# A change to a kernel

A Trainium2 kernel in Tile. Each change is traced through the code before it is run; then its result is given, and at the end why.

## The inputs

From the reference program:

~~~python
D_MODEL = 1024
BATCH = 1
SEQ = 128
DEPTH = 1
DEC_BATCH = 1
DEC_SEQ = 512
PAST_LEN = 128
GRID_W = 64
NA_HEADS = 8
HEAD_DIM = 64
NA_WIDTH = NA_HEADS * HEAD_DIM
WIN_R = 8
WIN_C = 16
ROPE_BASE = 10000.0
DN_HEADS = 8
DN_DK = 64
DN_DV = 64
DN_QK_WIDTH = DN_HEADS * DN_DK
DN_V_WIDTH = DN_HEADS * DN_DV
DN_CONV_CH = 2 * DN_QK_WIDTH + DN_V_WIDTH
CONV_W = 5
CHUNK = 64
D_FF = 4 * D_MODEL
N_MOD = 6
EPS = 1e-6
NEG_INF = -1e30
IN_SIZES = (NA_WIDTH, NA_WIDTH, NA_WIDTH, DN_CONV_CH, 2 * DN_HEADS, 2 * DN_HEADS, DN_V_WIDTH, D_MODEL, D_MODEL)
IN_COLS = 3 * NA_WIDTH + DN_CONV_CH + 4 * DN_HEADS + DN_V_WIDTH + 2 * D_MODEL
kernel_name = 'neighbourhood_deltanet_flow_step'
_drawn_inputs = setup_inputs
def setup_inputs(seed: int = 0) -> dict:
    key = jax.random.key(seed)
    ks = jax.random.split(key, 24)
    f32 = jnp.float32
    def nrm(k, shape, s):
        return jax.random.normal(k, shape, f32) * s
    dt = jnp.exp(jax.random.uniform(ks[16], (DEPTH, 2, DN_HEADS), f32, math.log(1e-3), math.log(1e-1)))
    return {
        'x_prompt': nrm(ks[0], (BATCH, SEQ, D_MODEL), 1.0),
        'x_sample': nrm(ks[1], (DEC_BATCH, DEC_SEQ, D_MODEL), 1.0),
        'c': nrm(ks[2], (DEC_BATCH, D_MODEL), 1.0),
        'cache_na_k': nrm(ks[3], (DEC_BATCH, DEPTH, NA_HEADS, PAST_LEN, HEAD_DIM), 1.0),
        'cache_na_v': nrm(ks[4], (DEC_BATCH, DEPTH, NA_HEADS, PAST_LEN, HEAD_DIM), 1.0),
        'state_delta': nrm(ks[5], (DEC_BATCH, DEPTH, 2, DN_HEADS, DN_DK, DN_DV), DN_DK ** -0.5),
        'c_ctx': nrm(ks[6], (D_MODEL,), 1.0),
        'w_ada': nrm(ks[7], (DEPTH, D_MODEL, N_MOD * D_MODEL), 0.5 * D_MODEL ** -0.5),
        'b_ada': nrm(ks[8], (DEPTH, N_MOD * D_MODEL), 0.02),
        'norm_pre1': 1.0 + nrm(ks[9], (DEPTH, D_MODEL), 0.05),
        'norm_post1': 1.0 + nrm(ks[10], (DEPTH, D_MODEL), 0.05),
        'norm_pre2': 1.0 + nrm(ks[11], (DEPTH, D_MODEL), 0.05),
        'norm_post2': 1.0 + nrm(ks[12], (DEPTH, D_MODEL), 0.05),
        'w_in': nrm(ks[13], (DEPTH, D_MODEL, IN_COLS), D_MODEL ** -0.5),
        'conv_w': nrm(ks[14], (DEPTH, CONV_W, DN_CONV_CH), CONV_W ** -0.5),
        'a_log': jnp.log(jax.random.uniform(ks[15], (DEPTH, 2, DN_HEADS), f32, 1.0, 16.0)),
        'dt_bias': dt + jnp.log(-jnp.expm1(-dt)),
        'dn_norm': 1.0 + nrm(ks[17], (DEPTH, DN_DV), 0.05),
        'na_rpb': nrm(ks[18], (DEPTH, NA_HEADS, 2 * WIN_R - 1, 2 * WIN_C - 1), 0.02),
        'w_ao': nrm(ks[19], (DEPTH, NA_WIDTH, D_MODEL), NA_WIDTH ** -0.5),
        'w_do': nrm(ks[20], (DEPTH, DN_V_WIDTH, D_MODEL), DN_V_WIDTH ** -0.5),
        'w_out': nrm(ks[21], (DEPTH, D_MODEL, D_MODEL), D_MODEL ** -0.5),
        'w_ff1': nrm(ks[22], (DEPTH, D_MODEL, D_FF), D_MODEL ** -0.5),
        'w_ff2': nrm(ks[23], (DEPTH, D_FF, D_MODEL), D_FF ** -0.5),
    }
def setup_inputs(seed=0):
    import zlib
    import numpy as np
    out = dict(_drawn_inputs(seed))
    spreads = {}
    factors = {'norm_post1': 3.523,
     'norm_pre2': 3.638,
     'norm_post2': 4.072,
     'dn_norm': 3.936,
     'na_rpb': 200.0,
     'cache_na_k': 2.699}
    for name, (base, spread) in spreads.items():
        noise = np.random.default_rng([zlib.crc32(name.encode()), seed]).standard_normal(out[name].shape)
        drawn = base * np.exp(spread * noise) if base else spread * noise
        out[name] = __import__('jax').numpy.asarray(drawn.astype(out[name].dtype))
    for name, factor in factors.items():
        out[name] = (out[name] * factor).astype(out[name].dtype)
    return out
~~~

## The kernel

This version passes the check below. Parts that the changes do not touch are left out, as marked.

~~~python
from contextlib import ExitStack
import numpy as np
import concourse.bass as bass
import concourse.tile as tile
from concourse import mybir
from concourse._compat import with_exitstack
F32 = mybir.dt.float32
F32R = mybir.dt.float32r
BF16 = mybir.dt.bfloat16
I32 = mybir.dt.int32
AF = mybir.ActivationFunctionType
ALU = mybir.AluOpType
AX = mybir.AxisListType
PSUM = bass.MemoryType.PSUM
P = 128
D = 1024
KT = 8
T = 640
HP = 4
EPS = 1e-6
NEG = -1e30
TILES = [(0, 128), (128, 128), (256, 128), (384, 128), (512, 128)]
HALVES = [(0, 320), (320, 320)]
FILL = ("qv", "vqmqmqmqmqmqmqmgmgagagagagagagaggagggggg")
PAIRS = [(0, 0), (1, 4), (2, 3), (3, 2), (4, 1)]
_CW = {}
def _const_arrays():
    p = np.arange(128)
    loc = p % 64
    same = (p[:, None] // 64) == (p[None, :] // 64)
# ... lines 31 to 54 left out
    res = []
    for i, parts in enumerate(packs):
# ... lines 57 to 72 left out
    for half, pp in ((0, pos // 64), (1, pos % 64)):
# ... lines 74 to 81 left out
def body(ctx: ExitStack, tc: tile.TileContext, I, O, dbg=None):
    nc = tc.nc
    dbg = dbg or {}
    V, S, G, PE = nc.vector, nc.scalar, nc.gpsimd, nc.tensor
# ... lines 86 to 88 left out
    cpool = ctx.enter_context(tc.tile_pool(name="cpool", bufs=1))
    wpool = ctx.enter_context(tc.tile_pool(name="wpool", bufs=4))
    pp = ctx.enter_context(tc.tile_pool(name="pp", bufs=2, space=PSUM))
    def ps_mm():
        return pp.tile([P, 512], F32, tag="mm", name="ps_mm", bufs=2)
    def ps_tp():
        return pp.tile([P, 512], F32, tag="tp", name="ps_tp", bufs=2)
    def ps_tb():
        return pp.tile([P, 512], F32, tag="tb", name="ps_tb", bufs=1)
# ... lines 98 to 105 left out
    def C(n):
        i, o, w = _CW[n]
        return cst[i][:, o : o + w]
# ... lines 109 to 115 left out
    def newton_rsqrt(pool, x, n, tag, post=1.0):
        y = pool.tile([P, n], F32, tag=tag + "y", name=tag + "y")
        t = pool.tile([P, n], F32, tag=tag + "t", name=tag + "t")
        i = pool.tile([P, n], I32, tag=tag + "i", name=tag + "i")
        V.tensor_scalar(i, x.bitcast(I32), 1, None, op0=ALU.logical_shift_right)
        V.tensor_scalar(y.bitcast(I32), i, -1.0, float(0x5F3759DF), op0=ALU.mult, op1=ALU.add)
        for it in range(3):
            V.scalar_tensor_tensor(t, y, -0.5, y, op0=ALU.mult, op1=ALU.mult)
            V.tensor_tensor(t, t, x, op=ALU.mult)
            V.scalar_tensor_tensor(y, t, 1.5, y, op0=ALU.add, op1=ALU.mult)
        if post != 1.0:
            V.tensor_scalar(y, y, post, None, op0=ALU.mult)
        return y
# ... lines 129 to 131 left out
    raw3 = [None, 0]
    def load_raw(src, pool=None, tag="raw"):
        if raw3[0] and tag == "raw":
            raw3[1] += 1
            if raw3[1] % 3 == 0:
                pool, tag = (raw3[0], 1), "raw3"
        pool = pool or (rawp if tag == "raw" else (wpool, 4))
        raw = pool[0].tile([P, 1024], F32, tag=tag, name="raw", bufs=pool[1])
        with tc.issue_after(behind[0]) if behind else ExitStack():
            lastd[0] = nc.sync.dma_start(raw, src).ins
        return raw
    def split(raw, kt, n, pool=None, eng=V):
        pool = pool or wpool
        hi = pool.tile([P, 1024], F32R, tag="whi", name="whi")
        lo = pool.tile([P, 1024], F32R, tag="wlo", name="wlo")
        S.copy(hi, raw)
        eng.tensor_tensor(lo, raw, hi.bitcast(F32), op=ALU.subtract)
        return [x.rearrange("p (k n) -> p k n", k=kt) for x in (hi, lo)]
    def load_w(src, kt, n, pool=None, eng=V):
        return split(load_raw(src), kt, n, pool, eng)
    def load_tok(src, n, pool=None):
        kt = 1024 // n
        res = []
        for i in range(src.shape[-1] // 1024):
            hi, lo = load_w(src[:, i * 1024 : i * 1024 + 1024], kt, n, pool)
            res += [(hi[:, j], lo[:, j]) for j in range(kt)]
        return res
    def mm3(out, pairs):
        n = len(pairs)
        for i, (ah, al, bh, bl) in enumerate(pairs):
            PE.matmul(out, ah, bh, start=(i == 0), stop=False)
            PE.matmul(out, ah, bl, start=False, stop=False)
            PE.matmul(out, al, bh, start=False, stop=(i == n - 1))
    csl = cpool.tile([P, KT, 32], F32, tag="csl", name="csl")
    b_ada = cpool.tile([P, 48], F32, tag="b_ada", name="b_ada")
    npre = cpool.tile([P, 16], F32, tag="npre", name="npre")
    mod1 = cpool.tile([P, 2, 8, 2], F32, tag="mod1", name="mod1")
    mod2 = cpool.tile([P, 2, 8, 2], F32, tag="mod2", name="mod2")
    g_d = tc.dram_tile([2, 2, D], F32, name="g_d")
    with tc.tile_pool(name="small0", bufs=1) as sp0:
        c2 = sp0.tile([P, 16], F32, tag="c2", name="c2")
        nc.scalar.dma_start(c2, I["c2"])
        nc.scalar.dma_start(b_ada, I["b_ada_c"])
        nc.scalar.dma_start(npre, I["norm_pre_c"])
        th0 = sp0.tile([P, 16], F32, tag="th0", name="th0")
        S.activation(th0, c2, AF.Tanh, scale=0.5)
        V.memset(csl, 0.0)
# ... lines 179 to 186 stand in the diff
            PE.matmul(ps[32 * g : 32 * g + 32, :256], csl[:, k, :], raws[k // 4][:, g, :],
                      start=(k < 4), stop=(k >= 4), tile_position=(0, 32 * g))
        rows = pool.tile([P, 256], F32, tag="gth", name="adarow", bufs=3)
        S.copy(rows, ps[:, :256])
        return rows
    def ada_cols(rows, kk, dst, bcol, nsel, pool):
        pc = ps_mm()
        for i in range(2):
            PE.matmul(pc[:, 2 * i : 2 * i + 2], rows[:, i * 128 : i * 128 + 128], C("sel"), start=True, stop=True)
        V.tensor_scalar(dst[:, 0, kk], pc[:, 0:2], b_ada[:, bcol + kk : bcol + kk + 1], None, op0=ALU.add)
# ... lines 197 to 208 stand in the diff
    def gate_bcast(which, pool):
        gB = pool.tile([P, 2, D], F32, tag="gB", name="gB", bufs=1)
        for r in range(2):
            nc.scalar.dma_start(gB[:, r], g_d[which, r : r + 1, :].to_broadcast([P, D]))
        return gB
    hctx = ExitStack()
    hpool = hctx.enter_context(tc.tile_pool(name="hpool", bufs=1))
    hhi = hpool.tile([P, KT, T], F32R, tag="hhi", name="hhi")
    hlo = hpool.tile([P, KT, T], F32R, tag="hlo", name="hlo")
    gctx = ExitStack()
    gp = gctx.enter_context(tc.tile_pool(name="gp", bufs=3, side="right", reuse_waits="tile"))
    rctx = ExitStack()
    tk = rctx.enter_context(tc.tile_pool(name="tk", bufs=1))
    ba = tk.tile([P, 5, 32], F32, tag="ba", name="ba")
    kqS = tk.tile([P, 2, HP, 644], F32, tag="kqS", name="kqS")
    kt = tk.tile([P, 5, 512], F32, tag="kt", name="kt")
# ... lines 225 to 229 left out
    SX = tk.tile([P, 10, 5, 8], F32, tag="SX", name="SX")
    rq2 = tk.tile([P, 10, 8], F32, tag="rq2", name="rq2")
    z_d = tc.dram_tile([P, 5, 512], F32, name="z_d")
    qk_d = tc.dram_tile([HP, 2, P, T], F32, name="qk_d")
    v_d = tc.dram_tile([5, P, 512], F32, name="v_d")
    vs_d = tc.dram_tile([2, 5, P, 512], F32, name="vs_d")
# ... lines 236 to 238 left out
    cv = cvx.enter_context(tc.tile_pool(name="cv", bufs=1, side="right", reuse_waits="tile"))
# ... lines 240 to 245 left out
    with tc.tile_pool(name="xp", bufs=1, side="right") as xp:
        xh = [kqS.rearrange("p i a c -> p (i a c)")[:, i * 2560 : i * 2560 + 2560].rearrange("p (t c) -> p t c", t=5)
              for i in range(2)]
        xT1 = kt.rearrange("p t c -> p (t c)").rearrange("p (k c) -> p k c", k=4)
        xT = [xa[k // 2][:, k % 2] for k in range(4)] + [xT1[:, k] for k in range(4)]
        rawp[:] = [xp, 6]
        with tc.manual_schedule(engines={mybir.EngineType.SP}):
# ... lines 253 to 280 left out
            for kk in range(KT + AHEAD):
# ... lines 282 to 292 left out
                for r, sl in ((0, slice(0, 128)), (1, slice(128, 640))):
                    S.activation(hhi[:, k, sl], xT[k][:, sl], AF.Identity,
                                 scale=mod1[:, 1, k, r : r + 1], bias=mod1[:, 0, k, r : r + 1])
# ... lines 296 to 298 left out
                for t in range(5):
                    a, w = TILES[t]
                    ah, al, bh, bl = hhi[:, k, a : a + w], hlo[:, k, a : a + w], zh[:, k % 2], zl[:, k % 2]
# ... lines 302 to 310 left out
    def tok_pairs(t, w):
        a, n = TILES[t]
        return [(hhi[:, k, a : a + n], hlo[:, k, a : a + n], *w[k]) for k in range(KT)]
    def feat_pairs(whi, wlo, half):
        a, w = HALVES[half]
        return [(whi[:, k], wlo[:, k], hhi[:, k, a : a + w], hlo[:, k, a : a + w]) for k in range(KT)]
# ... lines 317 to 319 left out
    for t in range(5):
        ps = zps[t]
        zz = cv.tile([P, 512], F32, tag="zz", name="zz", bufs=2)
        zt = cv.tile([P, 512], F32, tag="zt", name="zt", bufs=2)
        S.activation(zt, ps, AF.Tanh, scale=0.5)
        V.scalar_tensor_tensor(zz, zt, 1.0, ps, op0=ALU.add, op1=ALU.mult)
        G.tensor_tensor(zz, zz, dnw, op=ALU.mult)
# ... lines 327 to 331 left out
    for half in range(2):
        a, w = HALVES[half]
        ps = ps_mm()
# ... lines 335 to 341 left out
    ps = ps_mm()
# ... lines 343 to 352 left out
    V.tensor_scalar(t1, t1, 1.0, None, op0=ALU.add)
# ... lines 354 to 356 left out
    S.activation(t2, t2, AF.Exp, scale=-1.0)
    V.tensor_scalar(t3, t2, 2.0, None, op0=ALU.add)
    V.reciprocal(t3, t3)
    V.tensor_tensor(t2, t2, t3, op=ALU.mult)
    V.tensor_tensor(t3, t2, t2, op=ALU.mult)
# ... lines 362 to 364 left out
        V.tensor_tensor(po, po, t3, op=ALU.mult)
        V.tensor_scalar(po, po, 2.0 / n, None, op0=ALU.add)
    V.tensor_tensor(po, po, t2, op=ALU.mult)
    V.scalar_tensor_tensor(po, t1, 0.0, po, op0=ALU.max, op1=ALU.add)
# ... lines 369 to 381 left out
    for hq in range(2):
        hs = slice(64 * hq, 64 * hq + 64)
# ... lines 384 to 412 left out
    cb = cbx.enter_context(tc.tile_pool(name="cb", bufs=1, side="right", reuse_waits="tile"))
# ... lines 414 to 425 left out
    o, _ = _CW["h0"][1:]
    halves2 = cst[1][:, o + 127 : o + 129]
    for x in range(3):
        sT = (kqS[:, 1], kqS[:, 0], vT)[x]
        pss = ps_tb() if x == 0 else None
        for hp in range(HP):
            mt = 4 * x + hp
            whi, wlo = load_w(I["w_dn"][mt], KT, 128, eng=G)
# ... lines 434 to 468 left out
        if x < 2:
            s4 = cb.tile([P, 40], F32, tag="s4", name="s4")
            V.tensor_scalar(s4, ss.rearrange("p t h -> p (t h)") if x else pss[:, :40], 4 * EPS, None, op0=ALU.add)
            rs = newton_rsqrt(cb, s4, 40, "l2", post=(0.0625 if x == 0 else 1.0)).rearrange("p (t h) -> p t h", t=5)
# ... lines 473 to 486 left out
            for par in range(2):
                sl = slice(64 * par, 64 * par + 64)
# ... lines 489 to 494 left out
    od_d = tc.dram_tile([HP, P, T], F32, name="od_d")
    o_d = tc.dram_tile([5, P, 512], F32, name="o_d")
    gt_d = tc.dram_tile([16, P, T], F32, name="gt_d")
    dctx = ExitStack()
    dpx = ExitStack()
    dp = dpx.enter_context(tc.tile_pool(name="dp", bufs=1, side="right", reuse_waits="tile"))
    dn = dctx.enter_context(tc.tile_pool(name="dn", bufs=1, reuse_waits="tile"))
    rawp[:] = [gp, 2]
    kx = tk.tile([P, 2, 640], F32, tag="xa1", name="kx")
    KQb = [[dn.tile([P, 512], F32, tag=f"KQ{d}{i}", name=f"KQ{d}{i}") for d in range(2)] for i in range(2)]
    KQb.append([kx.rearrange("p a c -> p (a c)")[:, 512 * d : 512 * d + 512] for d in range(2)])
    YZb = [[dn.tile([P, 512], F32, tag=f"YZ{d}{i}", name=f"YZ{d}{i}") for i in range(2)] for d in range(2)]
    for d in range(2):
        for i in range(2):
            V.memset(YZb[d][i], 0.0)
    def bch(ap):
        return ap.unsqueeze(2).to_broadcast([P, 8, 64])
    def h8(ap):
        return ap.rearrange("p (h d) -> p h d", h=8)
    def tmp(name):
        return dp.tile([P, 512], F32, tag="tmp", name=name, bufs=2)
    def transpose4(src, out, ps=None):
        ps = ps_tp() if ps is None else ps
        for hp in range(HP):
            PE.transpose(ps[:, hp * 128 : hp * 128 + 128], src[:, hp * 128 : hp * 128 + 128], ident)
        S.copy(out.rearrange("p a b -> p (a b)"), ps)
    def decay(rl, neg, ps, scale=1.0):
        PE.matmul(ps, rl[0:30, 0:128], rl[0:30, 128:640], start=True, stop=False)
        PE.matmul(h8(ps), idb, negb[:, neg].unsqueeze(1).to_broadcast([P, 8, 64]), start=False, stop=True)
        Dm = tmp("Dm")
        S.activation(Dm, ps, AF.Exp, scale=scale)
        return Dm
    def hq_view(ap):
        return ap.rearrange("p (a q d) -> p q a d", a=4, q=2)
    HS = [slice(0, 64), slice(64, 128)]
    def grams(m):
        res = [ps_tp().rearrange("p (i a d) -> p i a d", i=2, a=4) for hq in range(2)]
        for hp in range(HP):
            for par in range(2):
                a = TS[m] + 64 * par
                for hq, hs in enumerate(HS):
                    PE.matmul(res[hq][HS[par], :, hp], kqS[hs, 0, hp, a : a + 64], kqS[hs, :, hp, a : a + 64], start=True, stop=True)
        return res
    QD = [slice(32 * i, 32 * i + 32) for i in range(4)]
    seen = set()
# ... lines 540 to 546 stand in the diff
            nc.gpsimd.dma_start(rls[d][6:30, 0:128], aj_d[5 * d + m].rearrange("a h t -> (a h) t"))
# ... lines 548 to 559 stand in the diff
                hc = slice(64 * h, 64 * h + 64)
                S.activation(DB[:, hc], Dm[:, hc], AF.Copy, scale=bp[:, m, 8 * d + h : 8 * d + h + 1])
            if d == 1:
                yield
                Dm = decay(rls[1], 1, ps_tb())
            if gr is None or mf != mb:
                if known:
                    gr = [gst[d][:, hq] for hq in range(2)]
                else:
                    gr = grams(m)
# ... lines 570 to 608 stand in the diff
            for qd in range(4):
                c0 = h * 64 + 32 * (qd % 2)
                PE.matmul(pg_[QD[qd], u * 32 : u * 32 + 32], U[32 * qd : 32 * qd + 16, d, c0 : c0 + 32],
                          Zp[32 * qd : 32 * qd + 16, u], start=True, stop=True, tile_position=(32 * qd, 32 * qd))
        Gm = dp.tile([P, 16, 32], F32, tag="Gm", name="Gm")
        S.copy(flat(Gm), pg_)
        yield
        pc_ = ps_tp()
        for u in range(16):
            for qd in range(4):
                PE.matmul(pc_[QD[qd], u * 32 : u * 32 + 32], Gm[QD[qd], u], Yp[QD[qd], u], start=True, stop=True,
                          tile_position=(32 * qd, 32 * qd))
        V.tensor_tensor(Yp[:, :, 16:32], Yp[:, :, 16:32], pc_.rearrange("p (u c) -> p u c", u=16)[:, :, 16:32], op=ALU.subtract)
        Zp = dp.tile([P, 16, 32], F32, tag="Zq", name="Zq")
        V.transpose(flat(Zp), flat(Yp))
        yield
        pg2 = ps_tb()
        for u in range(16):
            d, h = u // 8, u % 8
            for par in range(2):
                r1, r2 = QD[2 * par], QD[2 * par + 1]
                PE.matmul(pg2[r2, u * 32 : u * 32 + 32], U[r1, d, h * 64 + 32 : h * 64 + 64], Zp[r1, u], start=True, stop=True,
                          tile_position=(64 * par, 64 * par + 32))
        Gm = dp.tile([P, 16, 32], F32, tag="Gm", name="Gm")
        for par in range(2):
            r2 = QD[2 * par + 1]
            S.copy(flat(Gm)[r2], pg2[r2])
        yield
        pc2 = ps_tp()
        for h in range(8):
            for par in range(2):
                r1, r2 = QD[2 * par], QD[2 * par + 1]
                PE.matmul(pc2[r1, h * 32 : h * 32 + 32], Gm[r2, h], Yp[r2, h], start=True, stop=True,
# ... lines 642 to 648 stand in the diff
            S.copy(h8(YZ[1])[QD[qd], :, c0 : c0 + 32], Zp[QD[qd], 8:16])
        for par in range(2):
# ... lines 651 to 664 stand in the diff
        St = st[0]
        hv = halves(si, m)
        ts = [h[0] for h in hv]
        fx = [SX[:, si, i] for i in range(5)]
        def bhq(f, hq):
            return f[:, hq::2].unsqueeze(2).to_broadcast([P, 4, 64])
        if St is not None:
            ps = [ps_st(2 * hq).rearrange("p (i a d) -> p i a d", i=2, a=4) for hq in range(2)]
            for i in range(2):
                for hp in range(HP):
                    for d in range(2):
# ... lines 676 to 685 stand in the diff
        for h in range(8):
            hc = slice(h * 64, h * 64 + 64)
            for d in range(2):
                PE.matmul(pv[ts[d], hc], pr["YZ"][d][ts[d], hc], r[ts[d], hc], start=True, stop=True)
        if not last:
            vd = dn.tile([P, 512], F32, tag="vd", name="vd", bufs=1)
# ... lines 692 to 713 stand in the diff
            for hp in range(HP):
                for hq, hs in enumerate(HS):
                    hc = slice(128 * hp + 64 * hq, 128 * hp + 64 * hq + 64)
                    for d in range(2):
                        PE.matmul(pS[d][hs, hp], kt[ts[d], m[d], hc], vd[ts[d], hc], start=True, stop=True)
            for d in range(2):
                if St is not None:
                    V.tensor_tensor(Sn[:, d], Sn[:, d], pS[d], op=ALU.add)
                else:
                    S.copy(Sn[:, d], pS[d])
            st[0] = Sn
        o1 = ps_st(1)
        for h in range(8):
            hc = slice(h * 64, h * 64 + 64)
            for d in range(2):
                PE.matmul(o1[ts[d], hc], pr["KQD"][d][ts[d], hc], vn[ts[d], hc], start=True, stop=True)
        if not first:
            V.tensor_tensor(ot, ot, o1, op=ALU.add)
        elif St is not None:
            V.tensor_tensor(ot, qS, o1, op=ALU.add)
        else:
# ... lines 735 to 899 stand in the diff
    rctx.close()
    lctx = ExitStack()
    mctx = ExitStack()
    mb = mctx.enter_context(tc.tile_pool(name="mb", bufs=1, reuse_waits="tile"))
    brh = [None, mb.tile([P, HP, T], F32R, tag="aoh", name="aoh")][::-1]
    brl = [None, mb.tile([P, HP, T], F32R, tag="aol", name="aol")][::-1]
    dop = mb.tile([P, KT, T], F32, tag="dop", name="dop")
    mg = mctx.enter_context(tc.tile_pool(name="mg", bufs=1, reuse_waits="tile"))
    mcx = ExitStack()
    mc = mcx.enter_context(tc.tile_pool(name="mc", bufs=1, reuse_waits="tile"))
    with (
        tc.tile_pool(name="at0", bufs=2, side="right", reuse_waits="tile") as at0,
        tc.tile_pool(name="at", bufs=2, side="right", reuse_waits="tile") as at,
    ):
        def load_vw(hp):
            vw = at.tile([P, 4, 2, 256], F32, tag="vw", name="vw", bufs=1)
            for b in range(4):
                for kt in range(2):
                    nc.scalar.dma_start(vw[:, b, kt], v_rc[4 * kt : 4 * kt + 4, W0[b] : W0[b] + 32, hp * 128 : hp * 128 + 256])
            return vw
        W0 = (0, 8, 24, 32)
        v_rc = v_d.rearrange("t p e -> (t p) e")[128:640].rearrange("(r c) e -> r c e", c=64)
        vw = load_vw(0)
        rope = at0.tile([P, 1024], F32, tag="rope", name="rope", bufs=1)
        nc.scalar.dma_start(rope, I["rope"])
        ckT = at0.tile([P, HP, 128], F32, tag="ckT", name="ckT", bufs=1)
        nc.scalar.dma_start(ckT, I["ckT"])
        cvt = at0.tile([P, 512], F32, tag="cvt", name="cvt", bufs=1)
        nc.scalar.dma_start(cvt, I["cv"])
        vctx = at0.tile([P, 512], F32, tag="vctx", name="vctx", bufs=1)
        nc.scalar.dma_start(vctx, v_d[0])
# ... lines 931 to 935 left out
        for hp in range(HP):
            if hp == 2:
                vw = load_vw(2)
            qk = []
            rx = ExitStack()
            if hp == 0:
                for ins in hold:
                    rx.enter_context(tc.issue_after(ins))
            for mi in range(2):
                x = at0.tile([P, T], F32, tag=f"qk{mi}", name=f"qk{mi}", bufs=(1, 2)[mi])
# ... lines 946 to 962 left out
            for b in range(5):
# ... lines 964 to 978 left out
                for hq, ps in enumerate(sps):
                    h = 2 * hp + hq
                    st = at.tile([P, 8], F32, tag="st", name="st", bufs=4)
                    pr = at.tile([P, 384], F32, tag="pr", name="pr", bufs=3)
# ... lines 983 to 1004 left out
                for j in range(nj):
                    for hq, (hs, pT) in enumerate(zip(hh, pTs)):
                        h = 2 * hp + hq
                        if b == 4:
                            vv = vctx[:, h * 64 : h * 64 + 64]
                        elif j == 2:
                            vv = cvt[:, h * 64 : h * 64 + 64]
                        else:
                            vv = vw[:, b, j, (h % 4) * 64 : (h % 4) * 64 + 64]
# ... lines 1014 to 1025 left out
    def load_wo(n, pool):
        for _ in range(n):
            i = len(wo) // 4
            hi, lo = load_w(I["w_out"][i // 2, :, i % 2 * 1024 : i % 2 * 1024 + 1024], 4, 256, pool)
# ... lines 1030 to 1033 left out
        for hp in range(HP):
# ... lines 1035 to 1074 left out
    with (
        octx,
        tc.tile_pool(name="woB", bufs=5, side="right", reuse_waits="tile") as woB,
        tc.tile_pool(name="my", bufs=2, reuse_waits="tile") as my,
# ... lines 1079 to 1121 left out
    fa = lctx.enter_context(tc.tile_pool(name="ffa", bufs=1, reuse_waits="tile"))
# ... lines 1123 to 1163 left out
        def prod(raw, B, ps, first=True):
# ... lines 1165 to 1176 left out
        def add(out, a, ps):
            for s in range(2):
                V.tensor_tensor(out[:, s], a[:, s], ps[s], op=ALU.add)
        def done(out, op=ALU.min):
# ... lines 1181 to 1197 left out
        G.tensor_tensor(S2, A12, S2, op=ALU.add)
# ... lines 1199 to 1206 left out
    def fsplit(hi, lo, x, eng=V, neg=False):
# ... lines 1208 to 1214 left out
        for (fh, th), x in c.items():
# ... lines 1216 to 1218 left out
        res = {"pr": fprompt(c, [fa.tile([P, 4, 128], F32R, tag="pr" + n, name="pr" + n, bufs=2) for n in "hl"])}
# ... lines 1220 to 1253 left out
        def prod(name, w, ps, dst, first=True, new=False):
# ... lines 1255 to 1276 left out
        G.tensor_tensor(T2, B21, T2, op=ALU.add)
# ... lines 1278 to 1284 left out
    tpl = tctx.enter_context(tc.tile_pool(name="tpl", bufs=1, side="right", reuse_waits="tile"))
# ... lines 1286 to 1315 left out
    with tc.tile_pool(name="fin", bufs=2, side="right", reuse_waits="tile") as fin_:
        gB2 = gate_bcast(1, fin_)
        w = {(kh, nh): split(w2_raw(7, kh, nh), 2, 512) for nh in range(2) for kh in range(2)}
        for blk in (None, (0, 0), (1, 0), (0, 1), (1, 1)):
# ... lines 1320 to 1371 left out
    a["w_ada"] = tiles(wa, KT, 256)
# ... lines 1373 to 1382 left out
    a["w_v"] = tiles(w[:, 1024:1536], KT, 256)
    qk = np.stack([w[:, 0:512].reshape(D, 4, 128), w[:, 512:1024].reshape(D, 4, 128)], 2).reshape(D, 1024)
    a["w_qk"] = tiles(qk, KT, 128)
    gt = np.stack([w[:, 3616:4640].reshape(D, 8, 128), w[:, 4640:5664].reshape(D, 8, 128)], 2).reshape(D, 2048)
    a["w_gate"] = tiles(gt, KT, 128)
# ... lines 1388 to 1392 left out
    st = i["state_delta"][0, 0]
# ... lines 1394 to 1402 left out
    kr, kc = np.arange(256) // 32, np.arange(256) % 32
    for v, (c0, w0) in enumerate(((0, 0), (16, 8), (48, 32))):
        col = c0 + qc
        cs = np.clip(col - 8, 0, 48)
# ... lines 1407 to 1418 left out
    arrays, I, O = {}, {}, {}
    for n, v in a.items():
        arrays[f"in_{n}_dram"] = v
        I[n] = nc.dram_tensor(f"in_{n}_dram", v.shape, mybir.dt.from_np(v.dtype), kind="ExternalInput").ap()
    for n, s in _OUT.items():
        O[n] = nc.dram_tensor(f"out_{n}_dram", s, F32, kind="ExternalOutput").ap()
# ... lines 1425 to 1428 left out
    kc = np.asarray(r["out_kc_dram"]).reshape(HP, 2, 64, 128).transpose(0, 1, 3, 2).reshape(1, 1, 8, 128, 64)
    vc = np.asarray(r["out_vc_dram"]).reshape(128, 8, 64).transpose(1, 0, 2).reshape(1, 1, 8, 128, 64)
    st = np.asarray(r["out_st_dram"]).reshape(2, 64, 8, 64).transpose(0, 2, 1, 3).reshape(1, 1, 2, 8, 64, 64)
# ... lines 1432 to 1438 left out
~~~

## The check

Each version is built for the chip and then run in the instruction-level simulator with its race detector on. The run must end, and the outputs must be finite and agree with the reference within bounds. A version can fail by a data race, a semaphore race, a deadlock, NaN or inf, wrong values, a read of memory that it has not written, or a refusal by the build. The simulator fills memory that was never written with NaN and refuses most reads of bytes that still belong to an earlier tile. Tile gives a tile its slot at its first write; tiles of one tag take their slots in the order in which the code first writes them, while other ready work may be reordered; a deadlock over slots is found when the kernel is built.

## Change 1, to the kernel above

~~~diff
--- before.py
+++ after.py
@@ -179,8 +179,9 @@
         V.scalar_tensor_tensor(th0, th0, 1.0, c2, op0=ALU.add, op1=ALU.mult)
         V.tensor_scalar(csl[:, :, 0:2], th0.rearrange("p (k r) -> p k r", r=2), 0.5, None, op0=ALU.mult)
     def ada_rows(c, pool):
-        raws = [load_raw(I["w_ada"][c, :, i * 1024 : i * 1024 + 1024], tag=t).rearrange("p (k n) -> p k n", k=4)
-                for i, t in enumerate(("whi", "wlo") if pool is gp else ("raw", "raw"))]
+        raws = [load_raw(I["w_ada"][c, :, i * 1024 : i * 1024 + 1024]).rearrange("p (k n) -> p k n", k=4) for i in range(2)]
+        return ada_mul(raws, pool)
+    def ada_mul(raws, pool):
         ps = ps_mm()
         for k in range(KT):
             g = k % 4
@@ -197,12 +198,9 @@
         t = pool.tile([P, 2], F32, tag="adat", name="adat", bufs=2)
         V.tensor_scalar(t, pc[:, 2:4], b_ada[:, bcol + 8 + kk : bcol + 9 + kk], 1.0, op0=ALU.add, op1=ALU.add)
         V.tensor_scalar(dst[:, 1, kk], t, npre[:, nsel * 8 + kk : nsel * 8 + kk + 1], None, op0=ALU.mult)
-    def ada_gate(rows, which, j, pool):
+    def ada_gate(rows, which, j, pool, gb, gn):
         pc = ps_mm()
         PE.matmul(pc[:2, :256], C("sel"), rows, start=True, stop=True)
-        gb, gn = [pool.tile([2, 256], F32, tag="gth", name="gbn", bufs=3) for i in range(2)]
-        for i, x in enumerate((gb, gn)):
-            nc.sync.dma_start(x, I["gate_c"][which, j, i])
         V.tensor_tensor(gb, gb, pc[:2, :256], op=ALU.add)
         V.tensor_tensor(gb, gb, gn, op=ALU.mult)
         nc.sync.dma_start(g_d[which, :, j * 256 : j * 256 + 256], gb)
@@ -540,7 +538,9 @@
     gr_d = tc.dram_tile([4, P, 1024], F32, name="gr_d")
     def prep(mf, mb, buf):
         U = dp.tile([P, 2, 512], F32, tag="U", name="U", bufs=2)
-        KQD = []
+        KQD = [KQb[buf % 3][d] for d in range(2)]
+        pr = dict(KQD=KQD)
+        prs.append(pr)
         gr = None
         for d, m in ((0, mf), (1, mb)):
             nc.gpsimd.dma_start(rls[d][0:6, 128:640], ai_d[5 * d + m].rearrange("a b h t -> (a b) (h t)"))
@@ -548,12 +548,14 @@
         gst = [dp.tile([P, 2, 2, 4, 64], F32, tag="gst", name="gst", bufs=2) for d in range(2)]
         for d, m in ((0, mf), (1, mb)):
             if m in seen:
-                nc.scalar.dma_start(gst[d].rearrange("p q i a d -> p (q i a d)"), gr_d[m - 1])
+                nc.sync.dma_start(gst[d].rearrange("p q i a d -> p (q i a d)"), gr_d[m - 1])
         yield
+        def times(out, i, D, d):
+            for hq in range(2):
+                V.tensor_tensor(hq_view(out)[:, hq], gr[hq][:, i], hq_view(D)[:, hq], op=ALU.mult)
         for d, m in ((0, mf), (1, mb)):
             known = m in seen
-            if not known:
-                seen.add(m)
+            seen.add(m)
             Dm = decay(rls[d], 2 * d, ps_tb(), 1.0 - 2 * d)
             DB = tmp("DB")
             for h in range(8):
@@ -570,39 +572,19 @@
                     if mf != mb:
                         for hq in range(2):
                             S.copy(gst[d][:, hq], gr[hq])
-                        nc.scalar.dma_start(gr_d[m - 1], gst[d].rearrange("p q i a d -> p (q i a d)"))
-            for hq in range(2):
-                V.tensor_tensor(hq_view(U[:, d])[:, hq], gr[hq][:, 0], hq_view(DB)[:, hq], op=ALU.mult)
-            kq = KQb[buf % 3][d]
-            for hq in range(2):
-                V.tensor_tensor(hq_view(kq)[:, hq], gr[hq][:, 1], hq_view(Dm)[:, hq], op=ALU.mult)
-            KQD.append(kq)
-            if d == 0:
-                yield
-        U5 = U.rearrange("p d (h b c) -> p b (d h) c", h=8, b=4)
-        Ud = dp.tile([P, 16, 16], F32, tag="Ud", name="Ud")
-        V.tensor_scalar(Ud, U5[:, 0], C("blk")[:, 0:1], None, op0=ALU.mult)
-        for b in range(1, 4):
-            V.scalar_tensor_tensor(Ud, U5[:, b], C("blk")[:, b : b + 1], Ud, op0=ALU.mult, op1=ALU.add)
-        V.tensor_tensor(Ud, Ud, C("s16").unsqueeze(1).to_broadcast([P, 16, 16]), op=ALU.mult)
-        Y = dp.tile([P, 16, 16], F32, tag="Yd", name="Yd")
-        V.tensor_copy(Y, C("i16").unsqueeze(2).to_broadcast([P, 16, 16]))
-        for q in range(15, 0, -1):
-            w = 16 - q
-            tq = dp.tile([P, 16, 16], F32, tag="tq", name="tq")
-            V.stream_shuffle(tq[:, q:, :].rearrange("p c u -> p (c u)"), Y[:, q:, :].rearrange("p c u -> p (c u)"),
-                             [q] * 16 + [16 + q] * 16)
-            V.tensor_tensor(tq[:, q:, :], tq[:, q:, :], Ud[:, :, q].unsqueeze(1).to_broadcast([P, w, 16]), op=ALU.mult)
-            V.tensor_tensor(Y[:, q:, :], Y[:, q:, :], tq[:, q:, :], op=ALU.subtract)
-        yield
-        Yp = dp.tile([P, 16, 32], F32, tag="Yp", name="Yp", bufs=2)
-        Yx = Y.rearrange("p c u -> p u c")
-        for b in range(2):
-            V.tensor_scalar(Yp[:, :, 16 * b : 16 * b + 16], Yx, C("blk2")[:, b : b + 1], None, op0=ALU.mult)
-        Zp = dp.tile([P, 16, 32], F32, tag="Zp", name="Zp")
+                        nc.sync.dma_start(gr_d[m - 1], gst[d].rearrange("p q i a d -> p (q i a d)"))
+            def rest(d=d, Dm=Dm, DB=DB):
+                times(U[:, d], 0, DB, d)
+                times(KQD[d], 1, Dm, d)
+                if d == 1:
+                    el = eliminate(U)
+                    pr["Yp"], pr["Zp"] = next(el)
+                    elims.append(el)
+            later(0, "post", rest)
+            yield
         flat = lambda t: t.rearrange("p u c -> p (u c)")
-        V.transpose(flat(Zp), flat(Yp))
-        yield
+        assert pr["Yp"][1], "not yet eliminated"
+        Yp, Zp = pr["Yp"][0], pr["Zp"]
         pg_ = ps_tb()
         for u in range(16):
             d, h = u // 8, u % 8
@@ -642,7 +624,7 @@
                           tile_position=(64 * par + 32, 64 * par))
                 PE.matmul(pc2[r2, h * 32 : h * 32 + 32], Yp[r2, 8 + h], Gm[r2, 8 + h], start=True, stop=True,
                           tile_position=(64 * par + 32, 64 * par + 32))
-        YZ = [YZb[d][buf % 2] for d in range(2)]
+        pr["YZ"] = YZ = [YZb[d][buf % 2] for d in range(2)]
         for qd in range(4):
             c0 = 32 * (qd % 2)
             V.tensor_copy(h8(YZ[0])[QD[qd], :, c0 : c0 + 32], Yp[QD[qd], 0:8])
@@ -651,14 +633,39 @@
             r1, r2 = QD[2 * par], QD[2 * par + 1]
             S.activation(h8(YZ[0])[r1, :, 32:64], pc2[r1, :256].rearrange("p (h c) -> p h c", h=8), AF.Copy, scale=-1.0)
             S.activation(h8(YZ[1])[r2, :, 0:32], pc2[r2, :256].rearrange("p (h c) -> p h c", h=8), AF.Copy, scale=-1.0)
-        prs.append(dict(YZ=YZ, KQD=KQD))
+    def eliminate(U):
+        Yp = dp.tile([P, 16, 32], F32, tag="Yp", name="Yp", bufs=2)
+        Zp = dp.tile([P, 16, 32], F32, tag="Zp", name="Zp")
+        done = [Yp, False]
+        U5 = U.rearrange("p d (h b c) -> p b (d h) c", h=8, b=4)
+        Ud = dp.tile([P, 16, 16], F32, tag="Ud", name="Ud")
+        V.tensor_scalar(Ud, U5[:, 0], C("blk")[:, 0:1], None, op0=ALU.mult)
+        for b in range(1, 4):
+            V.scalar_tensor_tensor(Ud, U5[:, b], C("blk")[:, b : b + 1], Ud, op0=ALU.mult, op1=ALU.add)
+        V.tensor_tensor(Ud, Ud, C("s16").unsqueeze(1).to_broadcast([P, 16, 16]), op=ALU.mult)
+        Y = dp.tile([P, 16, 16], F32, tag="Yd", name="Yd")
+        V.tensor_copy(Y, C("i16").unsqueeze(2).to_broadcast([P, 16, 16]))
+        yield done, Zp
+        for q in range(15, 0, -1):
+            w = 16 - q
+            tq = dp.tile([P, 16, 16], F32, tag="tq", name="tq")
+            V.stream_shuffle(tq[:, q:, :].rearrange("p c u -> p (c u)"), Y[:, q:, :].rearrange("p c u -> p (c u)"),
+                             [q] * 16 + [16 + q] * 16)
+            V.tensor_tensor(tq[:, q:, :], tq[:, q:, :], Ud[:, :, q].unsqueeze(1).to_broadcast([P, w, 16]), op=ALU.mult)
+            V.tensor_tensor(Y[:, q:, :], Y[:, q:, :], tq[:, q:, :], op=ALU.subtract)
+            yield
+        Yx = Y.rearrange("p c u -> p u c")
+        for b in range(2):
+            V.tensor_scalar(Yp[:, :, 16 * b : 16 * b + 16], Yx, C("blk2")[:, b : b + 1], None, op0=ALU.mult)
+        V.transpose(Zp.rearrange("p u c -> p (u c)"), Yp.rearrange("p u c -> p (u c)"))
+        done[1] = True
     def halves(si, m):
         a = si % 2
         return [(slice(64 * a, 64 * a + 64), m[0]), (slice(64 - 64 * a, 128 - 64 * a), m[1])]
     def rhs(si, m):
         r = dn.tile([P, 512], F32, tag="r", name="r", bufs=2)
         for d, (sl, mm) in enumerate(halves(si, m)):
-            nc.gpsimd.dma_start(r[sl], vs_d[d, mm, sl])
+            nc.sync.dma_start(r[sl], vs_d[d, mm, sl])
         return r
     def step(si, n, r, st, first, last=False):
         m = PAIRS[n]
@@ -676,10 +683,18 @@
                         a = TS[m[d]] + ts[d].start
                         for hq, hs in enumerate(HS):
                             PE.matmul(ps[hq][ts[d], i, hp], kqS[hs, i, hp, a : a + 64], St[hs, d, hp], start=True, stop=True)
+            qS = dn.tile([P, 512], F32, tag="qS", name="qS", bufs=1)
+            for h in range(8):
+                hold[1] = S.activation(qS[:, 64 * h : 64 * h + 64], ps[h % 2][:, 1, h // 2], AF.Copy, scale=fx[3][:, h : h + 1]).ins
             kS = dn.tile([P, 512], F32, tag="kS", name="kS", bufs=1)
             for hq in range(2):
                 V.tensor_tensor(hq_view(kS)[:, hq], ps[hq][:, 0], bhq(fx[2], hq), op=ALU.mult)
             hold[0] = V.tensor_tensor(r, r, kS, op=ALU.subtract).ins
+        ot = dn.tile([P, 512], F32, tag="ot", name="ot", bufs=2)
+        if not first:
+            for sl, mm in hv:
+                nc.sync.dma_start(ot[sl], o_d[mm, sl])
+        if St is not None:
             yield
         pr = prs[n]
         pv = ps_st(1)
@@ -692,22 +707,14 @@
             V.tensor_tensor(h8(vd), h8(pv), bch(fx[1]), op=ALU.mult)
         vn = dn.tile([P, 512], F32, tag="vn", name="vn", bufs=1)
         V.tensor_tensor(h8(vn), h8(pv), bch(fx[0]), op=ALU.mult)
-        if St is not None:
-            qS = dn.tile([P, 512], F32, tag="qS", name="qS", bufs=1)
-            for h in range(8):
-                S.activation(qS[:, 64 * h : 64 * h + 64], ps[h % 2][:, 1, h // 2], AF.Copy, scale=fx[3][:, h : h + 1])
         if not last:
             Sn = dn.tile([P, 2, HP, 64], F32, tag="S", name="S", bufs=2)
             if St is not None:
                 for d in range(2):
                     for hp in range(HP):
                         S.activation(Sn[:, d, hp], St[:, d, hp], AF.Copy, scale=EgS[:, si, d, hp : hp + 1])
-        ot = dn.tile([P, 512], F32, tag="ot", name="ot", bufs=2)
-        if not first:
-            for sl, mm in hv:
-                nc.scalar.dma_start(ot[sl], o_d[mm, sl])
-            if St is not None:
-                hold[1] = G.tensor_tensor(ot, ot, qS, op=ALU.add).ins
+        if not first and St is not None:
+            V.tensor_tensor(ot, ot, qS, op=ALU.add)
         yield
         if not last:
             pS = [ps_st(2 * d)[:, :256].rearrange("p (a d) -> p a d", a=4) for d in range(2)]
@@ -735,165 +742,217 @@
             S.copy(ot, o1)
         if first:
             for sl, mm in hv:
-                nc.scalar.dma_start(o_d[mm, sl], ot[sl])
+                later(0, "end", lambda mm=mm, sl=sl: nc.sync.dma_start(o_d[mm, sl], ot[sl]))
         else:
-            fin.append(finish_o(ot, hv, fx[4], rq2[:, si]))
+            finish_o(ot, hv, fx[4], rq2[:, si])
     def finish_o(ot, hv, rq, rq2):
-        fz = dn.tile([P, 512], F32, tag="kS", name="fz")
-        S.activation(fz, ot, AF.Square)
-        s8 = dn.tile([P, 8], F32, tag="fs8", name="fs8", bufs=2)
-        V.tensor_reduce(s8, h8(fz), axis=AX.X, op=ALU.add)
-        V.tensor_tensor(s8, s8, rq2, op=ALU.mult)
-        V.tensor_scalar(s8, s8, EPS, None, op0=ALU.add)
-        rs = newton_rsqrt(dn, s8, 8, "fo")
-        V.tensor_tensor(rs, rs, rq, op=ALU.mult)
         zt = dn.tile([P, 512], F32, tag="fzt", name="fzt")
         for sl, mm in hv:
-            nc.scalar.dma_start(zt[sl], z_d[sl, mm])
-        G.tensor_tensor(h8(zt), h8(zt), bch(rs), op=ALU.mult)
-        V.tensor_tensor(ot, ot, zt, op=ALU.mult)
-        for _ in range(4):
-            yield
-        oT = dn.tile([P, HP, 128], F32, tag="fzt", name="oT")
-        transpose4(ot, oT)
-        for sl, mm in hv:
-            a = TILES[mm][0]
-            nc.scalar.dma_start(od_d[:, :, a + sl.start : a + sl.stop].rearrange("a p t -> p a t"), oT[:, :, sl])
-    def fill_v(c):
-        w = load_tok(I["w_v"][c], 256)
-        cs = slice(c * 256, c * 256 + 256)
-        for t in range(5):
-            ps = ps_mm()
-            mm3(ps[:, :256], tok_pairs(t, w))
-            vv = gp.tile([P, 320], F32, tag="gth", name="vv")
-            S.copy(vv[:, :256], ps[:, :256])
-            nc.gpsimd.dma_start(v_d[t, :, cs], vv[:, :256])
-            if t == 0:
-                nc.gpsimd.dma_start(O["vc"][:, cs], vv[:, :256])
-            yield
-    def fill_qk(i):
-        hp, mi = i // 2, i % 2
-        whi, wlo = load_w(I["w_qk"][i], KT, 128)
-        for half in range(2):
-            ps = ps_mm()
-            mm3(ps[:, :320], feat_pairs(whi, wlo, half))
-            vv = gp.tile([P, 320], F32, tag="gth", name="qk")
-            S.activation(vv, ps[:, :320], AF.Copy, scale=(-0.125 if mi == 0 else 1.0))
-            nc.gpsimd.dma_start(qk_d[hp, mi, :, half * 320 : half * 320 + 320], vv)
-            if mi == 1 and half == 0:
-                nc.gpsimd.dma_start(O["kc"][hp], vv[:, 0:128])
-            yield
-    def fill_gate(j):
-        whi, wlo = load_w(I["w_gate"][j], KT, 128)
-        for half in range(2):
-            th = gp.tile([P, 320], F32, tag="gth", name="gth")
-            ps = ps_mm()
-            mm3(ps[:, :320], feat_pairs(whi, wlo, half))
-            S.activation(th, ps[:, :320], AF.Tanh, scale=0.5)
-            nc.gpsimd.dma_start(gt_d[j, :, half * 320 : half * 320 + 320], th)
-            yield
-    def fill_mod(i):
-        rows = ada_rows(8 + i, gp)
-        yield lambda: ada_cols(rows, i, mod2, 24, 1, gp)
-    def fill_ada(i):
-        rows = ada_rows(16 + i, gp)
-        yield lambda: ada_gate(rows, i // 4, i % 4, gp)
-    def dense(kinds):
-        cnt = cnts
-        fns = dict(v=fill_v, q=fill_qk, g=fill_gate, m=fill_mod, a=fill_ada)
-        late = None
+            nc.sync.dma_start(zt[sl], z_d[sl, mm])
+        def squares():
+            fz = dn.tile([P, 512], F32, tag="kS", name="fz")
+            S.activation(fz, ot, AF.Square)
+            later(0, "end", lambda: norms(fz))
+        def norms(fz):
+            s8 = dn.tile([P, 8], F32, tag="fs8", name="fs8", bufs=2)
+            V.tensor_reduce(s8, h8(fz), axis=AX.X, op=ALU.add)
+            V.tensor_tensor(s8, s8, rq2, op=ALU.mult)
+            V.tensor_scalar(s8, s8, EPS, None, op0=ALU.add)
+            rs = newton_rsqrt(dn, s8, 8, "fo")
+            V.tensor_tensor(rs, rs, rq, op=ALU.mult)
+            later(1, "end", lambda: product(rs))
+        def product(rs):
+            V.tensor_tensor(h8(zt), h8(zt), bch(rs), op=ALU.mult)
+            V.tensor_tensor(ot, ot, zt, op=ALU.mult)
+            later(1, "mid", turned)
+        def turned():
+            oT = dn.tile([P, HP, 128], F32, tag="fzt", name="oT")
+            transpose4(ot, oT, ps_tb())
+            later(0, "end", lambda: store(oT))
+        def store(oT):
+            for sl, mm in hv:
+                a = TILES[mm][0]
+                nc.sync.dma_start(od_d[:, :, a + sl.start : a + sl.stop].rearrange("a p t -> p a t"), oT[:, :, sl])
+        later(1, "mid", squares)
+    class Unit:
+        def __init__(self, ch, i):
+            self.ch, self.i, self.extra = ch, i, []
+            self.src = I[dict(v="w_v", q="w_qk", g="w_gate")[ch]][i]
+        def load(self):
+            self.raw = [load_raw(self.src[:, b * 1024 : b * 1024 + 1024]) for b in range(self.src.shape[-1] // 1024)]
+        def cast(self):
+            self.w = [[wpool.tile([P, 1024], F32R, tag=t, name=t) for t in ("whi", "wlo")] for _ in self.raw]
+            for raw, (hi, lo) in zip(self.raw, self.w):
+                S.copy(hi, raw)
+        def sub(self):
+            for raw, (hi, lo) in zip(self.raw, self.w):
+                V.tensor_tensor(lo, raw, hi.bitcast(F32), op=ALU.subtract)
+            kt = 4 if self.ch == "v" else 8
+            self.w = [[x.rearrange("p (k n) -> p k n", k=kt) for x in w] for w in self.w]
+        def group(self, g):
+            if self.ch == "v":
+                return tok_pairs(g, [(w[0][:, j], w[1][:, j]) for w in self.w for j in range(4)]), 256
+            return feat_pairs(*self.w[0], g), 320
+        def out(self, g, ps, n):
+            ch, i = self.ch, self.i
+            y = gp.tile([P, 320], F32, tag="gth", name="gth")[:, :n]
+            if ch == "g":
+                S.activation(y, ps, AF.Tanh, scale=0.5)
+                to = [(gt_d[i, :, g * 320 : g * 320 + 320], n)]
+            elif ch == "v":
+                S.copy(y, ps)
+                to = [(v_d[g, :, i * 256 : i * 256 + 256], n)]
+                if g == 0:
+                    to.append((O["vc"][:, i * 256 : i * 256 + 256], n))
+            else:
+                hp, mi = i // 2, i % 2
+                S.activation(y, ps, AF.Copy, scale=(-0.125 if mi == 0 else 1.0))
+                to = [(qk_d[hp, mi, :, g * 320 : g * 320 + 320], n)]
+                if mi == 1 and g == 0:
+                    to.append((O["kc"][hp], 128))
+            for t, w in to:
+                later(0, "end", lambda t=t, w=w: nc.sync.dma_start(t, y[:, :w]))
+        def run(self):
+            for g in range(5 if self.ch == "v" else 2):
+                pairs, n = self.group(g)
+                ps = ps_mm()[:, :n]
+                for k, (ah, al, bh, bl) in enumerate(pairs):
+                    PE.matmul(ps, ah, bh, start=(k == 0), stop=False)
+                    PE.matmul(ps, ah, bl, start=False, stop=False)
+                    PE.matmul(ps, al, bh, start=False, stop=(k == KT - 1))
+                    if k == KT - 1:
+                        self.out(g, ps, n)
+                    yield 3 * n / 2400
+        def load_extra(self):
+            self.raws = [[load_raw(I["w_ada"][c, :, b * 1024 : b * 1024 + 1024], tag=t).rearrange("p (k n) -> p k n", k=4)
+                          for b, t in enumerate(("whi", "wlo"))] for _, _, c in self.extra]
+        def run_extra(self):
+            for (ch, i, c), raws in zip(self.extra, self.raws):
+                rows = ada_mul(raws, gp)
+                if ch == "m":
+                    later(1, "mid", lambda: ada_cols(rows, i, mod2, 24, 1, gp))
+                else:
+                    gn = gp.tile([2, 256], F32, tag="gth", name="gbn", bufs=3)
+                    gb = dn.tile([2, 256], F32, tag="gb", name="gb")
+                    for j, x in enumerate((gb, gn)):
+                        nc.sync.dma_start(x, I["gate_c"][i // 4, i % 4, j])
+                    later(1, "mid", lambda: ada_gate(rows, i // 4, i % 4, gp, gb, gn))
+                yield 0.9
+    def units(kinds):
+        res = []
         for ch in kinds:
-            i = cnt[ch]
-            cnt[ch] += 1
-            for new in fns[ch](i):
-                if late:
-                    late()
-                late = new
-                yield
-        if late:
-            late()
+            i = cnts[ch]
+            cnts[ch] += 1
+            if ch in "ma":
+                res[-1].extra.append((ch, i, (8 if ch == "m" else 16) + i))
+            else:
+                res.append(Unit(ch, i))
+        return res
     cnts = dict.fromkeys("vqgma", 0)
-    prs, fin = [], []
+    prs, elims, plan = [], [], {}
     hold = [None, None]
     now = [0]
-    def due(slots):
-        return tc.high_priority(offset=20000 - 200 * (now[0] + slots))
-    def ahead(slots, *gens):
-        with due(slots):
-            for g in gens:
+    def later(slots, phase, f):
+        plan.setdefault((now[0] + slots, phase), []).append(f)
+    def do(phase):
+        for f in plan.pop((now[0], phase), ()):
+            f()
+    for u in units(FILL[0]):
+        u.load()
+        u.cast()
+        u.sub()
+        for _ in u.run():
+            do("end")
+    raw3[0] = dn
+    us = units(FILL[1])
+    us[0].load()
+    us[1].load()
+    us[0].cast()
+    us[0].sub()
+    us[2].load()
+    us[0].raws = []
+    def dense():
+        for j, u in enumerate(us):
+            if j + 1 < len(us):
+                us[j + 1].load_extra()
+            if j + 3 < len(us):
+                us[j + 3].load()
+            if j + 1 < len(us):
+                us[j + 1].cast()
+                later(0, "end", us[j + 1].sub)
+            yield from u.run()
+            yield from u.run_extra()
+    E_ = mybir.EngineType
+    with tc.manual_schedule(engines={E_.PE, E_.DVE, E_.Activation, E_.SP}):
+        stream = dense()
+        def slot(*parts, elim=0, us=2.8):
+            for g in parts:
                 next(g, None)
-    for _ in dense(FILL[0]):
-        pass
-    with tc.manual_schedule(engines={mybir.EngineType.PE}):
-        units = dense(FILL[1])
-        fins = []
-        def slot(*parts):
-            for slots, g in parts:
-                ahead(slots, g)
-            fins.extend(fin)
-            fin.clear()
-            for f in fins:
-                ahead(4, f)
-            ahead(0, units)
+            do("mid")
+            t = 0
+            while t < us:
+                c = next(stream, None)
+                if c is None:
+                    break
+                t += c
+            do("end")
+            for _ in range(elim):
+                while elims and next(elims[0], 0) == 0:
+                    elims.pop(0)
+            do("post")
             now[0] += 1
+            return t > 0
         preps = [prep(*PAIRS[n], n) for n in range(5)]
         none = iter(())
-        raw3[0] = dn
-        for n in (0, 1):
-            ahead(1, preps[n])
-            for i in range(3):
-                slot(((1, 1, 8)[i], preps[n]))
-            if n == 0:
-                ahead(5, preps[n])
+        next(preps[0])
+        next(preps[1])
         for _ in range(3):
-            slot()
+            slot(preps[0], us=3.2)
         for _ in range(3):
-            slot((1, preps[0]))
+            slot(preps[1], elim=4, us=3.2)
+        slot(elim=4, us=3.2)
+        for _ in range(3):
+            slot(preps[0], elim=3)
         st = [None]
-        with due(0):
-            r = rhs(0, PAIRS[0])
+        r = rhs(0, PAIRS[0])
         for n in range(5):
             P0, P1, P2 = [preps[i] if i < 5 else none for i in (n, n + 1, n + 2)]
             s_ = step(2 * n, n, r, st, n <= 2)
             if n == 0:
-                slot((1, P0))
+                slot(P0, elim=1)
             else:
-                slot((1, s_), (1, P0))
-            ahead(2, P2)
-            ahead(6, P1)
-            slot((1, P2))
-            slot((1, s_))
-            with due(3):
-                r = rhs(2 * n + 1, PAIRS[n])
-            if n != 3:
-                slot((1, P2))
-            slot((1, s_), (8, P2))
+                slot(s_, P0, elim=1)
+            next(P2, None)
+            slot(P2, elim=2)
+            r = rhs(2 * n + 1, PAIRS[n])
+            slot(s_, elim=1)
+            slot(P2, elim=2)
+            slot(s_, P2)
             s_ = step(2 * n + 1, n, r, st, 0 < n <= 2, n == 4)
-            slot((1, s_))
-            slot((1, P1))
-            slot((1, s_))
+            slot(s_, elim=2)
+            slot(P1, elim=3)
             if n < 4:
-                with due(3):
-                    r = rhs(2 * n + 2, PAIRS[n + 1])
-            slot((1, P1))
-            slot((1, s_))
-            slot((1, P1))
+                r = rhs(2 * n + 2, PAIRS[n + 1])
+            slot(s_, elim=2)
             if n == 0:
                 so, si_ = [x.rearrange("(e k) (a q v) -> q k e a v", e=2, q=2, v=64) for x in (O["st"], I["state"])]
+                S0 = dn.tile([P, 2, HP, 64], F32, tag="S", name="S0", bufs=2)
                 for d in range(2):
                     for hq, hs in enumerate(HS):
-                        nc.scalar.dma_start(so[hq, :, d], st[0][hs, d])
-                st[0] = dn.tile([P, 2, HP, 64], F32, tag="S", name="S0", bufs=2)
+                        nc.sync.dma_start(S0[hs, d], si_[hq, :, d])
+            slot(P1, elim=2)
+            slot(s_, elim=1)
+            if n == 0:
                 for d in range(2):
                     for hq, hs in enumerate(HS):
-                        nc.scalar.dma_start(st[0][hs, d], si_[hq, :, d])
+                        nc.sync.dma_start(so[hq, :, d], st[0][hs, d])
+                st[0] = S0
+            slot(P1, elim=3)
             if n == 3:
                 dpx.close()
         raw3[0] = None
-        for _ in range(5):
-            slot()
-    for _ in units:
-        pass
+        while slot() or plan:
+            pass
     dump("od", od_d)
     behind.clear()
     dctx.close()
~~~

### Trace

1. Hunks in order.
 - `ada_rows` is split: `load_raw` now always uses tag "raw" there, and `ada_mul` holds the matmuls.
 - `ada_gate` receives `gb` and `gn`.
 - `prep` registers `pr` in `prs` early. `gst` and `gr_d` traffic moves to the sync queue. The products move into `rest`, deferred to phase "post".
 - `eliminate(U)` is a new generator over tags Yp (bufs=2), Zp, Ud, Yd and tq (the pool's bufs=1).
 - `rhs` loads on sync.
 - `step` forms `qS` in its first part, loads `ot` earlier and defers the `o_d` store.
 - `finish_o` becomes a chain of `later` calls over tags kS, fzt and fs8.
 - The fills become `Unit`, and `dense` interleaves them. Tag gb in `dn` is new.
 - PE, DVE, Activation and SP are all under `manual_schedule`. The slot loop is rewritten, and `S0` is loaded before the state store.

2. Rule used in the checks. With four engines in written order, a tile's first write is safe if it waits only for accesses written earlier. If the previous holder of the slot is still read later on the same engine, the wait can never end. The bounded tags below are tested this way.

3. Weight tiles, tags whi/wlo, bufs=4. `us[0]` (v) takes two of each. At j=0, `load_extra` of `us[1]` takes one and its `cast` one, which makes four. At j=1 the fifth needs a tile of `us[0]`, whose run is already written. In the middle the live set is unit j, its extra, unit j+1 and its extra: four. Could `us[j+1].run` come before its deferred `sub`? A q or g unit costs 16 × 0.4 = 6.4 and a v unit 40 × 0.32 = 12.8, against a slot of 2.8 or 3.2. An "end" phase therefore falls inside every unit, and `later(0, "end", us[j + 1].sub)` runs in time.

4. Tag gth, bufs=3. After an `out`, `run_extra` may add `rows` and `gn`, giving three live. The next `out` begins 0.4 + 0.9 + 7 × 0.4 = 4.1 later, so it is in a later slot, after the "end" store. If `rows` and `gn` are still held then, the new `y` is the third. The lambdas of `run_extra` bind loop names late, but each unit carries at most one extra.

5. Tags of `step` and `finish_o`. An iteration has 11 slots, with step parts at 1, 3, 5 and 6, 8, 10. Finishing at slot 5 gives `squares` at 6 mid, `norms` at 6 end, `product` at 7 end, `turned` at 8 mid and `store` at 8 end. `fz` (tag kS) follows the `kS` of slot 6, whose last reader `tensor_tensor(r, r, kS...)` is already written. `oT` (tag fzt) follows `zt`, last read at 7 end; the next `zt` at slot 10 follows the store. The third `ot` is needed at slot 1 of the next iteration, after `turned` at 8. `qS` is read by part 3 at the latest, before the next part 1.

6. `S0`, tag S, bufs=2. It is the third tile after the Sn of steps 0 and 1. The first Sn is last read by the `S.activation(Sn..., St...)` copies of part 2, written in slot 8, ahead of the `S0` loads. The output store reads `st[0]` after slot 10 sets it to the second Sn. This closes.

7. `prep` needs eight `next` calls: loads; d=0; d=1 first half; d=1 second half; pg; pc; pg2; final. Could n=3 load `gr_d` before n=2 stores it? preps[2] makes its fourth call in n=0 slot 5, and preps[3] makes its first in n=1 after slot 1. The order holds.

8. tmp has bufs=2. Dm and DB of d=0 are read by `rest` at "post" of their own slot, before the third call writes new ones. The two tp banks of `gr` for (0, 0) stay held over slots 0 to 2; no other ps_tp is written in those slots.

9. `eliminate`, count by hand. The first `next` writes Ud and Yd and yields `done, Zp`. The loop `for q in range(15, 0, -1)` gives 15 more yields, and one further call finishes, so 16 steps follow registration.
 - Slots 0, 1, 2 call preps[0] with elim=0. At slot 2 "post", `rest` with d == 1 registers elimination 0.
 - Slots 3, 4, 5 are `slot(preps[1], elim=4, us=3.2)`. Elimination 0 reaches 4, 8, then 12 steps, so q=4 is the last done.
 - preps[1] makes its d=0 call in slot 3, the first half of d=1 in slot 4 and the second half in slot 5. Its `rest` with d == 1 therefore runs at slot 5 "post".

10. Is it safe to start elimination 1 there? `el = eliminate(U); ... next(el)` writes `Ud = dp.tile([P, 16, 16], F32, tag="Ud", name="Ud")` and then `Y` with tag "Yd". The pool is `tc.tile_pool(name="dp", bufs=1, ...)` and neither tile overrides it, so each tag has one slot. Elimination 0 still has q=3, 2, 1 and its tail to go, in slot 6 (`slot(elim=4, us=3.2)`). Those lines read `Ud[:, :, q]` and read and write `Y` of elimination 0.

11. Following the wait: the first write of Ud(1) is `V.tensor_scalar(Ud, U5[:, 0], ...)` on DVE. It needs Ud(0) released, and that release needs all accessors of Ud(0), including the q=3 multiply. That multiply is also on DVE and is written later. DVE is in `manual_schedule`, so it cannot move ahead. Yd(1) has the same cycle. In the old code the q loop was written in one stretch, and `ahead(5, preps[n])` wrote the tail of elimination 0 before preps[1] began, so the two never overlapped.

12. Do later eliminations overlap? Elimination 1 gets 1 step in slot 6, 9 in slots 7 to 9, then 1, 2, 1, 2 in n=0: it ends at 16 in the fourth slot, before preps[2] registers in the fifth. Eliminations 2 to 4 have 13 + 1 + 2 = 16 steps before the next registration. Only the start-up overlaps, and it is unconditional. Elimination 0 itself would finish in slot 6, so the assert in slot 7 holds while the Python is traced; it does not stop the build first.

13. Space: tag gb adds about 1 KiB to `dn`; the total cannot be formed from the printed lines.

14. Weighing: the data flow appears sound elsewhere. The one-slot tags Ud and Yd are rewritten in DVE order ahead of the last uses of the previous tiles, a cycle on every schedule. The forecast is a slot deadlock found when the kernel is built.

Verdict before the run: it deadlocks (chance of passing: 4 in 100).

### Result

The version deadlocked.

~~~text
DeadlockException: Deadlock detected!
Tile Ud_2593 (needed by I-2594, InstTensorScalarPtr from kernel.py::642) is waiting for a slot of tag 'Ud' (without tag= or offset=, a tile's tag is its name) of pool 'dp' (bufs=1); all of that tag's slots are held by Ud_2333.
If the tiles on a line above must be live at the same time, raise bufs= for their tag or give some of them another tag.
  line 1484, in kernel: with tile.TileContext(nc, schedule_with_timeline_sim=True) as tc:
~~~

## Trying a fix

Steps 9 to 11 already found this fault. In the message Ud_2593, needed by I-2594, is the second elimination's tile, and Ud_2333, holding the one slot of tag Ud in dp, is the first's. The repair must finish the first's 16 steps before slot 5's "post"; more steps need no space.

~~~diff
--- before.py
+++ after.py
@@ -910,5 +910,5 @@
             slot(preps[0], us=3.2)
         for _ in range(3):
-            slot(preps[1], elim=4, us=3.2)
+            slot(preps[1], elim=6, us=3.2)
         slot(elim=4, us=3.2)
         for _ in range(3):
~~~

Three slots with six steps offer 18, so elimination 0 ends before "post" of slot 5 registers elimination 1. The four steps of slot 6 then go to elimination 1: 4 + 9 + 1 + 2 = 16, ending in the second slot of n=0. Its Zp write follows the slot 7 reads of the first Zp, and Yp has two buffers. Space is unchanged. The risk is a fault that the deadlock hid, such as one in a left-out line. Chance of passing: 72 in 100.

The patched version gave wrong values.

~~~text
output 0 (1, 128, 1024): relative error 1.653e-01 (under 2e-2 is asked for); farthest at (0, 21, 724): 0.47545456886291504 for -3.719482660293579
output 1 (1, 512, 1024): relative error 2.243e-06 (under 2e-2 is asked for); farthest at (0, 321, 152): 9.051956176757812 for 9.052013397216797
output 2 (1, 1, 8, 128, 64): relative error 5.079e-07 (under 2e-2 is asked for); farthest at (0, 0, 3, 10, 34): 0.37700676918029785 for 0.3770023584365845
output 3 (1, 1, 8, 128, 64): relative error 5.164e-07 (under 2e-2 is asked for); farthest at (0, 0, 1, 89, 5): 0.7917584180831909 for 0.7917618751525879
output 4 (1, 1, 2, 8, 64, 64): relative error 1.218e-01 (under 2e-2 is asked for); farthest at (0, 0, 0, 1, 9, 0): 0.08732187747955322 for 0.4169640839099884
~~~

### A second try, on top of the first

The slot deadlock is gone, and a second fault that it hid shows. Outputs 0 and 4, the prompt's tokens and the state stored at n == 0, are wrong by 1.653e-01 and 1.218e-01, while output 1, the sample's, is right. That isolates preps[0], for pair (0, 0). The first call of a prep writes `rls[d][0:6, 128:640]` and `rls[d][6:30, 0:128]`, indexed by d only. The change writes `next(preps[1])` directly after `next(preps[0])`, so tiles 1 and 4 overwrite tile 0's rows before `decay(rls[d], ...)` reads them in slots 0 to 2. Tile then orders those reads after the wrong write. The loads of preps[1] have to follow preps[0]'s fourth call. Later preps already comply: `next(P2, None)` follows the last decay of preps[n + 1].

~~~diff
--- before.py
+++ after.py
@@ -906,7 +906,7 @@
         none = iter(())
         next(preps[0])
-        next(preps[1])
         for _ in range(3):
             slot(preps[0], us=3.2)
+        next(preps[1])
         for _ in range(3):
             slot(preps[1], elim=6, us=3.2)
~~~

Slots 0 to 2 now read tile 0's rows, and the loads for tiles 1 and 4 wait for those reads before slot 3 uses them. The order of prs stays 0, 1, and seen holds only 0 at the moved call, so no gst load appears. Tile counts and elimination steps are unchanged. Since all slots closed and three outputs already agree to about 1e-6, little risk remains beyond a further error confined to the prompt. Chance of passing: 94 in 100.

The patched version passed the check.

The run confirms both causes: the eliminations no longer overlap, and all outputs agree once the loads of preps[1] follow the decays of preps[0]. The patch cures both faults, though it was not run on a chip. It gives up issuing those loads ahead of slots 0 to 2. The first try's "The repair must finish the first's 16 steps" is too strong: a second slot for Ud and Yd would also break the cycle, if space allowed.

## Why change 1 failed

Tile gives a slot at the first write, and an engine in written order cannot reach the last use of the old tile from behind that write. Before the change each elimination's q loop was written in one stretch, and the tail of the first came before the second prep began. Buffers kept across preps follow another rule: a reader gets the last write written before it. The old start-up wrote the loads of the second prep after all three decays of the first.

On a chip. The build stops while the instructions are being ordered, so no program exists and nothing reaches a chip.

The trace in hindsight. Steps 9 to 11 decided the deadlock and hold. Step 11 named Yd as a second one-slot cycle, which the message does not report; the same count cures it. Step 14's "The data flow appears sound elsewhere" proved false. Step 7 followed the first calls for `gr_d`, but not for `rls[d]`, which the same calls rewrite. The counts of step 12 hold for the failing version; in the patched version elimination 1 takes 4 + 9 + 1 + 2 steps. Step 13 left the space total open because lines are missing; the patched version carries gb and builds.

To carry over. When a computation is cut into generator steps on an engine held in written order, count the steps left when the next instance makes its first write, and compare the live instances with the slots of every tag. Starting the generator, not merely queuing it, is what takes the slot. Then follow each buffer that the instances share: a load written before the earlier instance's reads gives wrong values, and no deadlock or race.
